# A change to a kernel

A Trainium2 kernel in raw Bass. Each change is traced through the code before it is run; then its result is given, and at the end why.

## The inputs

From the reference program:

~~~python
D_MODEL = 1024
BATCH = 1
SEQ = 128
DEPTH = 1
DEC_BATCH = 1
DEC_SEQ = 1024
PAST_LEN = 128
GRID_W = 64
CHUNK = 128
A_GROUPS = 4
A_GROUP_DIM = 128
A_WIDTH = A_GROUPS * A_GROUP_DIM
MLA_HEADS = 4
QK_NOPE = 128
QK_ROPE = 64
ROPE_DIM = QK_ROPE
V_DIM = 128
Q_RANK = 384
KV_RANK = 256
B_WIDTH = MLA_HEADS * V_DIM
Q_BLOCK = 128
ROPE_THETA = 10000.0
IN_COLS = 2 * A_WIDTH + Q_RANK + KV_RANK + ROPE_DIM
SPLITS = (A_WIDTH, 2 * A_WIDTH, 2 * A_WIDTH + Q_RANK, 2 * A_WIDTH + Q_RANK + KV_RANK)
MIX_WIDTH = A_WIDTH + B_WIDTH
N_KEYS = 128
N_EXPERTS = N_KEYS * N_KEYS
PEER_HEADS = 8
PEER_HALF = 128
PEER_QDIM = 2 * PEER_HALF
PEER_TOPK = 16
PEER_BLOCK = 128
ALPHA = (2.0 * DEPTH) ** 0.25
BETA = (8.0 * DEPTH) ** -0.25
EPS = 1e-6
kernel_name = "hybrid_diffusion_chunkmlp_mla_peer_step"
_drawn_inputs = setup_inputs
def setup_inputs(seed: int = 0) -> dict:
    key = jax.random.key(seed)
    ks = jax.random.split(key, 32)
    f32 = jnp.float32
    nrm = lambda k, shape, s: jax.random.normal(k, shape, f32) * s
    L, D = DEPTH, D_MODEL
    return {
        "x_prompt": nrm(ks[0], (BATCH, SEQ, D), 1.0),
        "x_sample": nrm(ks[1], (DEC_BATCH, DEC_SEQ, D), 1.0),
        "cache_ckv": nrm(ks[2], (DEC_BATCH, L, PAST_LEN, KV_RANK), 1.0),
        "cache_krope": nrm(ks[3], (DEC_BATCH, L, PAST_LEN, ROPE_DIM), 1.0),
        "c": nrm(ks[4], (DEC_BATCH, D), 1.0),
        "c_ctx": nrm(ks[5], (D,), 1.0),
        "w_mod": nrm(ks[6], (L, D, 6 * D), D ** -0.5),
        "b_mod": nrm(ks[7], (L, 6 * D), 0.01),
        "w_in": nrm(ks[8], (L, D, IN_COLS), D ** -0.5),
        "w_s": nrm(ks[9], (L, A_GROUPS, CHUNK, CHUNK), CHUNK ** -0.5),
        "b_s": 1.0 + nrm(ks[10], (L, A_GROUPS, CHUNK), 0.01),
        "g_q": 1.0 + nrm(ks[11], (L, Q_RANK), 0.01),
        "w_qb": nrm(ks[12], (L, Q_RANK, MLA_HEADS * (QK_NOPE + QK_ROPE)), Q_RANK ** -0.5),
        "g_kv": 1.0 + nrm(ks[13], (L, KV_RANK), 0.01),
        "w_kvb": nrm(ks[14], (L, KV_RANK, MLA_HEADS * (QK_NOPE + V_DIM)), KV_RANK ** -0.5),
        "w_o": nrm(ks[15], (L, MIX_WIDTH, D), BETA * MIX_WIDTH ** -0.5),
        "ln1_g": 1.0 + nrm(ks[16], (L, D), 0.01),
        "ln1_b": nrm(ks[17], (L, D), 0.01),
        "w_pq": nrm(ks[18], (L, D, PEER_HEADS * PEER_QDIM), D ** -0.5),
        "sub_keys": nrm(ks[19], (L, PEER_HEADS, 2, N_KEYS, PEER_HALF), PEER_HALF ** -0.5),
        "u_tab": nrm(ks[20], (L, N_EXPERTS, D), D ** -0.5),
        "v_tab": nrm(ks[21], (L, N_EXPERTS, D), BETA),
        "ln2_g": 1.0 + nrm(ks[22], (L, D), 0.01),
        "ln2_b": nrm(ks[23], (L, D), 0.01),
    }
def setup_inputs(seed=0):
    import zlib
    import numpy as np
    out = dict(_drawn_inputs(seed))
    spreads = {}
    factors = {'cache_ckv': 4.936,
     'cache_krope': 6.761,
     'b_s': 6.266,
     'g_q': 8.0,
     'g_kv': 5.393,
     'ln2_g': 5.634,
     'ln2_b': 5.816}
    for name, (base, spread) in spreads.items():
        noise = np.random.default_rng([zlib.crc32(name.encode()), seed]).standard_normal(out[name].shape)
        drawn = base * np.exp(spread * noise) if base else spread * noise
        out[name] = __import__('jax').numpy.asarray(drawn.astype(out[name].dtype))
    for name, factor in factors.items():
        out[name] = (out[name] * factor).astype(out[name].dtype)
    return out
~~~

## The kernel

This version passes the check below. Parts that the changes do not touch are left out, as marked.

~~~python
import math
from contextlib import ExitStack
import numpy as np
import concourse.bass as bass
from concourse import mybir
F32 = mybir.dt.float32
F32R = mybir.dt.float32r
BF16 = mybir.dt.bfloat16
U32 = mybir.dt.uint32
ALU = mybir.AluOpType
ACT = mybir.ActivationFunctionType
AX = mybir.AxisListType
P = 128
D = 1024
DK = D // P
SEQ, DEC, PAST = 128, 1024, 128
T = SEQ + DEC
NT = T // P
G, GD = 4, 128
# ... lines 20 to 29 left out
PH, NKEY, TOPK = 8, 128, 16
HS = 2 * PH
PAIRS = PH * TOPK
# ... lines 33 to 38 left out
TB = 32
CB = CW // TB
UB = 4
U = 8
# ... lines 43 to 46 left out
class Count:
    def __init__(self, eng, sem):
        self.eng, self.sem, self.n = eng, sem, 0
        eng.sem_inc(sem, 1)
        eng.sem_clear(sem)
    def step(self, ins):
        self.n += 1
        ins.then_inc(self.sem, 1)
        self.eng.wait_ge(self.sem, self.n)
class Chain:
    def __init__(self, eng, sem):
        self.eng, self.sem, self.n = eng, sem, 0
    def step(self, ins):
        self.n += 1
        ins.then_inc(self.sem, 1)
        self.eng.wait_ge(self.sem, self.n)
def build(nc, a):
    es = ExitStack()
    used = set()
    def sb(stack, name, shape, dt=F32):
        return stack.enter_context(nc.sbuf_tensor(name, shape, dt))
    def sem(name):
        assert name not in used
        used.add(name)
        return es.enter_context(nc.semaphore(name))
    with es:
# ... lines 73 to 75 left out
        PS = [es.enter_context(nc.psum_tensor(f"bank{b}", [P, 512], F32)) for b in range(8)]
# ... lines 77 to 82 left out
        h2T = big[:, 0:DK * T].rearrange("p (i k t) -> p i k t", i=NT, k=DK)
# ... lines 84 to 99 left out
def mixer_inputs(nc, a, sb, sem, PS, ident, modc, sp1, silu, bmod, aoT, boT, qT, qrT, krT, kT, vv):
    with ExitStack() as c:
# ... lines 102 to 148 left out
        trl, tra, trq, qlT_ready, ao_ev, q_ev, k_ev, v_ev, qr_ready, qr_ev = (sem(f"a_{n}") for n in (
            "trl", "tra", "trq", "qlT", "ao", "qev", "kev", "vev", "qr", "qrev"))
        q_mm, k_mm, v_mm, r_mm = sem("a_qmm"), sem("a_kmm"), sem("a_vmm"), sem("a_rmm")
        stored = sem("a_stored")
        nw = 12
        with nc.Block() as block:
# ... lines 155 to 170 left out
            def _(pool):
                pool.memset(ident[:, :], 0.0).then_inc(id0, 1)
                pool.wait_ge(id0, 1)
                pool.affine_select(out=ident[:, :], in_=ident[:, :], compare_op=ALU.not_equal, fill=1.0,
                                   base=0, pattern=[[-1, P]], channel_multiplier=1).then_inc(id1, 1)
                pool.wait_ge(id1, 1)
            def rotate(dve, out, ps, heads):
                for half in range(2):
                    for part in range(heads):
# ... lines 180 to 182 left out
                        ins = dve.tensor_tensor(o[:, :, half, :], x[:, :, 1 - half, :], w[:, :, half, :], ALU.mult)
                return ins
            def dve_tile(dve, i, m):
                ch = Count(dve, chain)
# ... lines 187 to 209 left out
                else:
# ... lines 211 to 213 left out
                    for half in range(2):
                        ins = dve.tensor_tensor(kr[:, half, :], t1[:, 0:ROPE], t2[:, 0:ROPE], ALU.add)
# ... lines 216 to 225 left out
                for g in range(G):
                    sl = slice(g * GD, (g + 1) * GD)
                    ins = dve.scalar_tensor_tensor(aout[:, sl], PS[4][:, sl], b_s[:, g:g + 1], u[:, sl],
# ... lines 229 to 241 left out
            def _(dve):
# ... lines 243 to 248 left out
                dve.tensor_scalar(sp1[:, 0, :, :], modc[:, DK:2 * DK, :], 1.0, None, ALU.add).then_inc(mod_ready, 1)
# ... lines 250 to 259 left out
            def act_tile(act, i, slot, first=False, last=False):
# ... lines 261 to 276 left out
                key = 0 if first else i * P + P
                act.wait_ge(q_mm, i + 1)
                act.activation(qT[:, :, bass.ds(i * P, P)], PS[5][:, :].rearrange("p (h t) -> p h t", h=H),
                               ACT.Copy).then_inc(q_ev, 1)
                act.wait_ge(k_mm, i + 2)
                act.activation(kT[:, :, bass.ds(key, P)], PS[7][:, :].rearrange("p (h t) -> p h t", h=H),
                               ACT.Copy).then_inc(k_ev, 1)
                act.wait_ge(v_mm, i + 2)
                row = 0 if first else i + 1
                act.activation(vv[:, row, :], PS[6][:, :], ACT.Copy).then_inc(v_ev, 1)
                act.wait_ge(tra, i + 1)
                act.activation(aoT[:, :, bass.ds(i * P, P)], PS[5][:, :].rearrange("p (g t) -> p g t", g=G),
                               ACT.Copy).then_inc(ao_ev, 1)
                act.wait_ge(trq, i + 1)
                act.activation(qrT[:, :, bass.ds(i * P, P)], PS[7][:, 0:2 * P].rearrange("p (h t) -> p h t", h=2),
                               ACT.Copy).then_inc(qr_ev, 1)
            @block.scalar
            def _(act):
# ... lines 295 to 307 left out
                act.activation(kT[:, :, P:2 * P], PS[7][:, :].rearrange("p (h t) -> p h t", h=H),
                               ACT.Copy).then_inc(k_ev, 1)
                act.wait_ge(v_mm, 1)
                act.activation(vv[:, 1, :], PS[6][:, :], ACT.Copy).then_inc(v_ev, 1)
# ... lines 312 to 344 left out
            def finish(pe, i):
# ... lines 346 to 367 left out
                mm.then_inc(q_mm, 1)
# ... lines 369 to 375 left out
                pe.wait_ge(q_ev, i + 1)
# ... lines 377 to 412 left out
def attention(nc, a, sb, sem, PS, ident, modc, sp1, silu, bmod, boT, qT, qrT, krT, kT, vv):
    with ExitStack() as c:
# ... lines 415 to 431 left out
        with nc.Block() as block:
# ... lines 433 to 444 left out
            def scores(pe, h, n, nkeys, key0):
                half = (h % 2) * ROPE
                for b in range((nkeys + CW - 1) // CW):
                    if not (isinstance(n, int) and n == 0):
                        pe.wait_ge(e_ready, n * 3 - 2 + b)
                    w = width(b, nkeys)
                    ks = slice(key0 + b * CW, key0 + b * CW + w)
                    pe.matmul(PS[b][:, 0:w], qc[:, h, :], kT[:, h, ks], start=True, stop=False)
                    mm = pe.matmul(PS[b][:, 0:w], qrc[half:half + ROPE, h // 2, :], krT[half:half + ROPE, ks],
                                   start=False, stop=True)
                    mm.then_inc(s_ready, inc(nkeys))
# ... lines 456 to 500 left out
            def dve_tile(dve, i, nkeys):
# ... lines 502 to 506 left out
                for h in range(H):
# ... lines 508 to 513 left out
                    dve.reduce_max(mx[:, t:t + 1], part[:, t, 0:nb_], AX.X).then_inc(m_ready, 1)
                    dve.wait_ge(m_ready, n + 1)
                    dve.tensor_scalar(nb[:, t:t + 1], mx[:, t:t + 1], -SCALE, None, ALU.mult).then_inc(b_ready, 1)
# ... lines 517 to 525 left out
                    dve.reduce_sum(sm[:, t:t + 1], sums[:, t, 0:nb_], AX.X).then_inc(r_sum, 1)
# ... lines 527 to 530 left out
                    dve.tensor_scalar(on[:, t, :], PS[6][:, 0:VD], ri[:, t:t + 1], None, ALU.mult).then_inc(n_ready, 1)
            @block.vector
            def _(dve):
# ... lines 534 to 538 left out
                dve.tensor_tensor(modc[:, J0:, :], PS[7][:, 0:8 * DK].rearrange("p (j c) -> p j c", c=2), bc,
                                  ALU.add).then_inc(m_made, 1)
                dve.wait_ge(m_made, 1)
                dve.tensor_scalar(sp1[:, 1, :, :], modc[:, 4 * DK:5 * DK, :], 1.0, None,
                                  ALU.add).then_inc(mod_ready, 1)
                dve.wait_ge(mod_ready, 1)
            def act_tile(act, i, nkeys):
                nb_ = (nkeys + CW - 1) // CW
                for h in range(H):
# ... lines 548 to 553 left out
                    if nkeys == NKS:
                        act.wait_ge(t_ready, n * 3 + 2)
                        act.wait_ge(t_ev, n * 3 + 1)
                        act.activation(prT[:, t, CW:2 * CW], PS[4][:, 0:CW], ACT.Copy).then_inc(t_ev, 1)
                    act.wait_ge(o_ev, n + 1)
                    act.activation(boT[:, h, bass.ds(i * P, P)], PS[6][:, 0:P], ACT.Copy).then_inc(bo_ev, 1)
# ... lines 560 to 564 left out
def residual_one(nc, a, sb, sem, PS, ident, modc, sp1, aoT, boT, big, x1_dram, gate_dram):
    with ExitStack() as c:
# ... lines 567 to 587 left out
        with nc.Block() as block:
            @block.sync
            def _(sp):
# ... lines 591 to 599 left out
                sp.wait_ge(x1_ready, NT)
                sp.dma_start(x1_dram[T - P:T, :], x1[:, :]).then_inc(st1, 16)
                sp.wait_ge(st1, NT * 16)
# ... lines 603 to 663 left out
            def dve_tile(dve, i, m, last=False):
                ch = Count(dve, chain)
# ... lines 666 to 668 left out
                for n in range(2):
                    sl = slice(n * 512, (n + 1) * 512)
                    ins = dve.tensor_tensor(r[:, sl], gate[:, m, sl], PS[n][:, :], ALU.mult)
# ... lines 672 to 674 left out
                dve.scalar_tensor_tensor(y[:, :], xt[:, :], ALPHA, r[:, :], ALU.mult, ALU.add).then_inc(xa_ready, 1)
# ... lines 676 to 680 left out
                dve.tensor_scalar(ve[:, :], mv[:, 1:2], EPS, None, ALU.add).then_inc(ve_ready, 1)
# ... lines 682 to 687 left out
                dve.tensor_tensor(x1[:, :], y[:, :], ln_b[:, :], ALU.add).then_inc(x1_ready, 1)
# ... lines 689 to 700 left out
def gate_rows(at, before, gate, gcol, ones, modc, ident, PS, g_col, g_mm, g_ev):
# ... lines 702 to 710 left out
    def act_part(act):
        for q in range(2 * DK // 4):
            act.wait_ge(g_mm, n0 + 4 * q + 4)
            m, half = divmod(q, 2)
            act.activation(gate[:, m, half * 512:(half + 1) * 512], PS[7][:, :], ACT.Copy).then_inc(g_ev, 1)
    def dve_part(dve):
        for n in range(2 * DK):
            m, k = divmod(n, DK)
            if n0 + n >= 2:
                dve.wait_ge(g_mm, n0 + n - 1)
            dve.tensor_scalar(gcol[:, n % 2, :], ones[:, :], modc[:, at + k, m:m + 1], None,
                              ALU.mult).then_inc(g_col, 1)
# ... lines 723 to 741 stand in the diff
        ri = sb(c, "rir", [P, PH])
        out = sb(c, "out", [P, 2, 3, PAIRS])
# ... lines 744 to 775 stand in the diff
                for k in range(2):
                    sp.wait_ge(st_out[k], len(DT) * P // TB // 2 * 16)
            @block.gpsimd
            def _(pool):
                pool.iota(k16[:, :, :], pattern=[[1, TOPK], [0, TOPK]], base=0, channel_multiplier=0,
# ... lines 781 to 809 stand in the diff
                        pe.wait_ge(h2n_ev, n)
                    for k in range(DK):
                        mm = pe.transpose(PS[4 + k // 4][:, (k % 4) * P:(k % 4 + 1) * P], h2T[:, i, k, :], ident[:, :])
                    mm.then_inc(h2n_mm, 1)
                def turn(i):
                    d = DT.index(i)
                    pe.wait_ge(o_ready, i + 1)
                    if d:
                        pe.wait_ge(idx_ev, d)
                    for w in range(3):
                        mm = pe.transpose(PS[7][:, w * P:(w + 1) * P], out[:, i % 2, w, :], ident[:, :])
                    mm.then_inc(idx_mm, 1)
                def scatter(i):
# ... lines 823 to 829 stand in the diff
                            if f == 0:
                                pe.wait_ge(h2n_ev, NS)
                            if f >= 3:
                                pe.wait_ge(st_ev, f - 2)
                            for t in range(U // 2):
                                k = e * (U // 2) + t
                                mm = pe.matmul(PS[4 + f % 3][:, t * P:(t + 1) * P], cb[:, n % 2, k, :],
                                               ra[:, n % 2, k, :], start=True, stop=True)
                            mm.then_inc(sc_mm, 1)
# ... lines 839 to 843 left out
                ahead(1)
                for i in range(NT):
                    if i in DT:
                        turn(i)
                    if i - 1 in DT:
                        scatter(i - 1)
                    if i + 2 < NT:
                        ahead(i + 2)
# ... lines 852 to 868 stand in the diff
                    act.activation(h2T[:, i, 0:4, :], PS[4][:, :].rearrange("p (k c) -> p k c", k=4), ACT.Copy)
                    act.activation(h2T[:, i, 4:8, :], PS[5][:, :].rearrange("p (k c) -> p k c", k=4),
                                   ACT.Copy).then_inc(h2n_ev, 1)
                def exps(i):
                    act.wait_ge(e_in, i + 1)
                    act.activation(ex[:, :, :], fs[:, :, :], ACT.Exp).then_inc(e_out, 1)
                def turn(i):
# ... lines 876 to 882 stand in the diff
                    block_no = n // BU
                    if block_no >= 2 and n % BU == 0:
                        act.wait_ge(st_out[block_no % 2], (block_no // 2) * 16)
                    for e in range(2):
                        f = 2 * n + e
                        act.wait_ge(sc_mm, f + 1)
                        at = (n % BU) * U + e * (U // 2)
                        act.activation(wbuf[:, block_no % 2, :, at:at + U // 2].rearrange("p i t -> p t i"),
                                       PS[4 + f % 3][:, :].rearrange("p (t i) -> p t i", t=U // 2),
                                       ACT.Copy).then_inc(st_ev, 1)
                def scatter(i):
                    d = DT.index(i)
                    act.wait_ge(idx_ev, d + 1)
                    for x in range(NU):
                        n = d * NU + x
# ... lines 898 to 906 stand in the diff
                            staged(n - 1)
                    staged(d * NU + NU - 1)
                def ahead(i):
                    lists(i)
                    if i in STILES:
                        natural(STILES.index(i))
# ... lines 913 to 918 stand in the diff
                    if i - 1 in DT:
                        scatter(i - 1)
                    if i + 2 < NT:
                        ahead(i + 2)
                scatter(NT - 1)
# ... lines 924 to 934 stand in the diff
                    for half in range(2):
                        sl = slice(half * 8, half * 8 + 8)
                        for l in range(HS):
                            ins = dve.max(top[:, l, sl], s[:, b, l, :])
                        ch.step(ins)
                        for l in range(HS):
                            ins = dve.max_index(ti[:, l, sl], top[:, l, sl], s[:, b, l, :])
                        if half == 0:
                            ch.step(ins)
                            for l in range(HS):
                                ins = dve.match_replace(s[:, b, l, :], top[:, l, sl], s[:, b, l, :], LOW)
                            ch.step(ins)
                    ins.then_inc(listed, 1)
                    dve.wait_ge(listed, i + 1)
                def heads(i):
                    b = i % 2
# ... lines 951 to 973 stand in the diff
                    dve.tensor_scalar(ab[:, 0, :, :], fp[:, :, :], 4, None, ALU.logical_shift_right)
                    ch.step(dve.tensor_scalar(ab[:, 1, :, :], fp[:, :, :], TOPK - 1, None, ALU.bitwise_and))
                    dve.tensor_tensor(fs[:, :, :], fs[:, :, :],
# ... lines 977 to 993 stand in the diff
                    share = gS[:, STILES.index(i), :] if i in STILES else out[:, b, 2, :]
                    ins = dve.tensor_tensor(share.rearrange("p (h k) -> p h k", h=PH), ex[:, :, :],
                                            ri[:, :].rearrange("p (h o) -> p h o", o=1).to_broadcast([P, PH, TOPK]),
                                            ALU.mult)
                    if i in STILES:
                        ins = dve.scalar_tensor_tensor(ids[:, STILES.index(i), :], out[:, b, 0, :], float(NKEY),
                                                       out[:, b, 1, :], ALU.mult, ALU.add)
                    ins.then_inc(o_ready, 1)
                    dve.wait_ge(o_ready, i + 1)
                def scatter(i):
                    d = DT.index(i)
                    dve.wait_ge(idx_ev, d + 1)
                    for x in range(NU):
                        n = d * NU + x
                        if n >= 2:
# ... lines 1009 to 1021 stand in the diff
                    if i - 1 in DT:
                        scatter(i - 1)
                scatter(NT - 1)
def experts(nc, a, sb, sem, PS, big, h2T, ids, gS, x1_dram, g_dram, gate_dram):
    NEt = NE // P
    ND = len(DENSE)
    GT = ND * NEt
# ... lines 1029 to 1034 left out
    with ExitStack() as c:
# ... lines 1036 to 1078 left out
        with nc.Block() as block:
            @block.sync
            def _(sp):
# ... lines 1082 to 1126 left out
                sp.wait_ge(y_out, NT * 16)
            @block.gpsimd
            def _(pool):
                def gather(k):
                    if k >= R:
                        pool.wait_ge(v_done, k - R + 1)
                    pool.indirect_dma_start(
                        out=ring[:, k % R, :], out_offset=None, in_=a["uv"],
                        in_offset=bass.IndirectOffsetOnAxis(ap=ids[:, k // P, k % P:k % P + 1], axis=0)).then_inc(
                            ring_in[k % R], 16)
                def norm(n):
                    y = r_of(n)
                    pool.wait_ge(n_ready, n + 1)
                    pool.tensor_tensor(y, y, ln_g, ALU.mult).then_inc(y_mul, 1)
                    pool.wait_ge(y_mul, n + 1)
                    pool.tensor_tensor(y, y, ln_b, ALU.add).then_inc(y_ready, 1)
# ... lines 1143 to 1190 left out
            def gelu_pair(act, b):
                act.wait_ge(u_dot, 2 * b + 2)
                at = slice(2 * b % 8, 2 * b % 8 + 2)
                act.activation(gl[:, at], av[:, at], ACT.Gelu).then_inc(s_gelu, 1)
# ... lines 1195 to 1198 left out
            def _(act):
                def split_h(n):
# ... lines 1201 to 1203 left out
                    for half in range(2):
                        ks = slice(4 * half, 4 * half + 4)
                        act.activation(hR[:, ks, :].rearrange("p k (t c) -> p k t c", t=CT),
                                       h2T[:, i:i + CT, ks, :].rearrange("p t k c -> p k t c"),
                                       ACT.Copy).then_inc(h_r, 1)
                split_h(0)
                for g in range(-3, GT):
# ... lines 1211 to 1213 left out
                    if 0 <= x < GT:
# ... lines 1215 to 1217 left out
                        act.activation(cR[:, x % 2, :], ga[:, x % 2, :], ACT.Copy).then_inc(c_r, 1)
                    x = g + 1
                    if 0 <= x < GT:
# ... lines 1221 to 1223 left out
                        act.activation(vR[:, x % 2, :], vw[:, x % 2, :], ACT.Copy).then_inc(v_r, 1)
# ... lines 1225 to 1227 left out
                    if x < GT:
# ... lines 1229 to 1231 left out
                        act.activation(uR[:, x % 2, :, :], uw[:, x % 2, :, :], ACT.Copy).then_inc(u_r, 1)
# ... lines 1233 to 1243 left out
            def _(dve):
                ch = Chain(dve, chain)
                def split_h(n):
                    i = DENSE[n][0]
                    for half in range(2):
                        ks = slice(4 * half, 4 * half + 4)
                        dve.wait_ge(h_r, 2 * n + half + 1)
                        dve.tensor_tensor(hL[:, ks, :].rearrange("p k (t c) -> p k t c", t=CT),
                                          h2T[:, i:i + CT, ks, :].rearrange("p t k c -> p k t c"),
                                          hR[:, ks, :].bitcast(F32).rearrange("p k (t c) -> p k t c", t=CT),
                                          ALU.subtract).then_inc(h_l, 1)
                def dot_pair(b):
                    for k in (2 * b, 2 * b + 1):
                        dve.wait_ge(ring_in[k % R], (k // R + 1) * 16)
                        dve.tensor_tensor_reduce(out=ring[:, k % R, 0:D], in0=ring[:, k % R, 0:D],
                                                 in1=whole(STILES[k // P]), scale=1.0, scalar=0.0, op0=ALU.mult,
                                                 op1=ALU.add, accum_out=av[:, k % 8:k % 8 + 1]).then_inc(u_dot, 1)
                def add_pair(b):
                    at = slice(2 * b % 8, 2 * b % 8 + 2)
                    t, j = divmod(2 * b, P)
                    dve.wait_ge(s_gelu, b + 1)
                    dve.tensor_tensor(cs[:, at], gl[:, at], gS[:, t, j:j + 2], ALU.mult).then_inc(c_mul, 1)
                    dve.wait_ge(c_mul, b + 1)
                    for k in (2 * b, 2 * b + 1):
                        one = cs[:, k % 8:k % 8 + 1]
                        if k % P == 0:
                            dve.tensor_scalar(accS[:, t, :], ring[:, k % R, D:2 * D], one, None,
                                              ALU.mult).then_inc(v_done, 1)
                        else:
                            dve.wait_ge(v_done, k)
                            dve.scalar_tensor_tensor(accS[:, t, :], ring[:, k % R, D:2 * D], one, accS[:, t, :],
                                                     ALU.mult, ALU.add).then_inc(v_done, 1)
                def read_sums(n):
# ... lines 1277 to 1280 left out
                    for t in range(CT):
                        for half in range(2):
                            sl = slice(half * 512, (half + 1) * 512)
                            ins = dve.tensor_tensor(rD[t][:, sl], gate_1[:, sl], ACC[2 * t + half][:, :], ALU.mult)
                    ins.then_inc(acc_read, 1)
                    dve.wait_ge(acc_read, n + 1)
                def norm_in(n):
# ... lines 1288 to 1292 left out
                    dve.scalar_tensor_tensor(y, x1_of(n), ALPHA, y, ALU.mult, ALU.add).then_inc(x1_used, 1)
# ... lines 1294 to 1298 left out
                    dve.tensor_scalar(ve[:, :], mv[:, 1:2], EPS, None, ALU.add).then_inc(ve_ready, 1)
                def norm_out(n):
# ... lines 1301 to 1303 left out
                    dve.tensor_scalar(y, y, mv[:, 0:1], rs[:, 0:1], ALU.subtract, ALU.mult).then_inc(n_ready, 1)
                    dve.wait_ge(n_ready, n + 1)
                split_h(0)
                for g in range(-3, GT):
# ... lines 1308 to 1315 left out
                    if 0 <= x < GT:
                        dve.wait_ge(c_r, x + 1)
                        dve.tensor_tensor(cL[:, x % 2, :], ga[:, x % 2, :], cR[:, x % 2, :].bitcast(F32),
                                          ALU.subtract).then_inc(c_l, 1)
                        dve.wait_ge(v_r, x + 1)
                        dve.tensor_tensor(vL[:, x % 2, :], vw[:, x % 2, :], vR[:, x % 2, :].bitcast(F32),
                                          ALU.subtract).then_inc(v_l, 1)
                    x = g + 3
                    if x < GT:
                        dve.wait_ge(u_r, x + 1)
                        dve.tensor_tensor(uL[:, x % 2, :, :], uw[:, x % 2, :, :], uR[:, x % 2, :, :].bitcast(F32),
                                          ALU.subtract).then_inc(u_l, 1)
# ... lines 1328 to 1330 left out
                    if 0 <= x < GT:
# ... lines 1332 to 1335 left out
                        dve.tensor_tensor(gv, gv, gw[:, x // UB % 2, :, x % UB, :], ALU.mult).then_inc(c_f, 1)
# ... lines 1337 to 1345 left out
def kernel(x_prompt, x_sample, cache_ckv, cache_krope, c, c_ctx, w_mod, b_mod, w_in, w_s, b_s,
# ... lines 1347 to 1366 left out
    arrays = {
        "x": x,
        "xT": x.reshape(NT, P, DK, P).transpose(0, 3, 2, 1),
        "cond": np.stack([n["c_ctx"].reshape(DK, P), n["c"].reshape(DK, P)], -1).transpose(1, 0, 2),
        "w_mod": n["w_mod"][0].reshape(DK, P, 6 * DK, P).transpose(2, 1, 0, 3),
        "b_mod": n["b_mod"][0].reshape(6 * DK, P).T,
# ... lines 1373 to 1375 left out
        "g_q": n["g_q"][0].reshape(QK, P).T,
        "g_kv": every_row(n["g_kv"][0]),
        "w_qn": rows(wqb[:, :, :NOPE].reshape(QR, -1), QK),
        "w_qr": rows(wqb[:, :, NOPE:].reshape(QR, -1), QK),
        "w_kn": rows(wkvb[:, :, :NOPE].reshape(KVR, -1), KK),
        "w_v": rows(wkvb[:, :, NOPE:].reshape(KVR, -1), KK),
        "cckT": rows(n["cache_ckv"][0, 0].T, KK),
        "ckrT": n["cache_krope"][0, 0].T,
        "rot": table,
# ... lines 1385 to 1391 stand in the diff
        "v": n["v_tab"][0].reshape(NE // P, P, D),
        "ln2_g": every_row(n["ln2_g"][0]),
        "ln2_b": every_row(n["ln2_b"][0]),
    }
    nc = bacc.Bacc("TRN2", target_bir_lowering=False, num_devices=1)
    ins, aps = {}, {}
    for name, v in arrays.items():
        v = np.ascontiguousarray(v)
# ... lines 1400 to 1408 left out
~~~

## The check

Each version is built for the chip and then run in the instruction-level simulator with its race detector on. The run must end, and the outputs must be finite and agree with the reference within bounds. A version can fail by a data race, a semaphore race, a deadlock, NaN or inf, wrong values, a read of memory that it has not written, or a refusal by the build. The simulator fills memory that was never written with NaN and refuses most reads of bytes that still belong to an earlier tile.

## Change 1, to the kernel above

~~~diff
--- before.py
+++ after.py
@@ -723,19 +723,24 @@
         dve.wait_ge(g_ev, q0 + 4)
     return pe_part, act_part, dve_part
 def routing(nc, a, sb, sem, PS, ident, h2T, ids, gS, g_dram):
+    CAND = PAIRS + 8
     with ExitStack() as c:
-        wp = sb(c, "wp", [P, DK, HS * NKEY])
+        wpq = sb(c, "wpq", [P, 3, 4, DK, P])
         wbuf = sb(c, "wbuf", [P, 2, NKEY, TB])
         sub = sb(c, "sub", [P, HS, NKEY])
+        qs = sb(c, "qs", [P, 2, 4, P])
         s = sb(c, "s", [P, 2, HS, NKEY])
         top = sb(c, "top", [P, HS, TOPK])
         ti = sb(c, "ti", [P, HS, TOPK], U32)
         itb = sb(c, "itb", [P, HS, TOPK], BF16)
-        cand = sb(c, "cand", [P, PH, TOPK, TOPK])
+        cand = sb(c, "cand", [P, PH, CAND])
         fs = sb(c, "fs", [P, PH, TOPK])
         fp = sb(c, "fp", [P, PH, TOPK], U32)
         ab = sb(c, "ab", [P, 2, PH, TOPK], U32)
         abb = sb(c, "abb", [P, 2, PH, TOPK], BF16)
+        low = sb(c, "low", [P, PH, TOPK], BF16)
+        key = sb(c, "key", [P, HS, TOPK, TOPK], BF16)
+        eq = sb(c, "eq", [P, HS, TOPK, TOPK], BF16)
         k16 = sb(c, "k16", [P, TOPK, TOPK], BF16)
         ex = sb(c, "ex", [P, PH, TOPK])
         sm = sb(c, "smr", [P, PH])
@@ -744,32 +749,35 @@
         idxb = sb(c, "idxb", [P, 2, 2, P], BF16)
         wf = sb(c, "wf", [P, 2, P])
         iob = sb(c, "iob", [P, P], BF16)
+        iox = sb(c, "iox", [P, P, U], BF16)
         ra = sb(c, "ra", [P, 2, U, P])
-        e2 = sb(c, "e2", [P, 2, U, P], BF16)
+        e2 = sb(c, "e2", [P, 2, P, U], BF16)
         cb = sb(c, "cb", [P, 2, U, P])
-        wg = wbuf[:, :, :, :].rearrange("p b i t -> p b (i t)").rearrange("p b (l d) -> p b l d", l=4)
-        eqf = cand[:, :, :, :].rearrange("p h k s -> p (h k s)")
-        eq = eqf[:, 0:PH * TOPK * TOPK // 2].bitcast(BF16).rearrange("p (h k s) -> p h k s", h=PH, k=TOPK)
-        pick = eqf[:, PH * TOPK * TOPK // 2:].bitcast(BF16).rearrange("p (h k s) -> p h k s", h=PH, k=TOPK)
-        wq_in = [sem(f"r_wq{k}") for k in range(2)]
+        wq_in = [sem(f"r_wq{k}") for k in range(3)]
         sub_in, const = sem("r_sub"), sem("r_const")
-        wp_mm, wp_a, wp_d = sem("r_wpmm"), sem("r_wpa"), sem("r_wpd")
+        q_mm, q_ev, key_in, key_out = sem("r_qmm"), sem("r_qev"), sem("r_keyin"), sem("r_keyout")
         s_mm, s_ev, listed, chain = sem("r_smm"), sem("r_sev"), sem("r_listed"), sem("r_chain")
         h2n_mm, h2n_ev = sem("r_h2nmm"), sem("r_h2nev")
         e_in, e_out, o_ready, idx_mm, idx_ev = (sem(f"r_{n}") for n in ("ein", "eout", "o", "idxmm", "idxev"))
-        hot, cb_ready, sc_mm, st_ev = (sem(f"r_{n}") for n in ("hot", "cb", "scmm", "stev"))
+        hot, row_ready, cb_ready, sc_mm, st_ev = (sem(f"r_{n}") for n in ("hot", "row", "cb", "scmm", "stev"))
         st_out = [sem(f"r_stout{k}") for k in range(2)]
         DT = [i for i in range(NT) if i not in STILES]
         NU = P // U
         BU = TB // U
+        UD = 3
         with nc.Block() as block:
             @block.sync
             def _(sp):
                 sp.dma_start(sub[:, :, :], a["sub"]).then_inc(sub_in, 16)
-                for q in range(4):
-                    if q >= 2:
-                        sp.wait_ge(wp_mm, (q - 1) * DK)
-                    sp.dma_start(wg[:, q % 2, :, :], a["w_pqT"][q, :, :, :]).then_inc(wq_in[q % 2], 16)
+                def load_w(n):
+                    if n >= 3:
+                        sp.wait_ge(q_mm, n - 2)
+                    sp.dma_start(wpq[:, n % 3, :, :, :], a["w_pq"][n % 4, :, :, :, :]).then_inc(wq_in[n % 3], 16)
+                for n in range(4 * DT[0] + 8):
+                    load_w(n)
+                for b in range(len(DT) * P // TB):
+                    if 4 * DT[0] + 8 + b < 4 * NT:
+                        load_w(4 * DT[0] + 8 + b)
                 for b in range(len(DT) * P // TB):
                     sp.wait_ge(st_ev, 2 * BU * (b + 1))
                     sp.dma_start(g_dram[b, :, :, :], wbuf[:, b % 2, :, :]).then_inc(st_out[b % 2], 16)
@@ -781,29 +789,37 @@
                           allow_small_or_imprecise_dtypes=True).then_inc(const, 1)
                 pool.iota(iob[:, :], pattern=[[1, P]], base=0, channel_multiplier=0,
                           allow_small_or_imprecise_dtypes=True).then_inc(const, 1)
+                pool.iota(iox[:, :, :], pattern=[[1, P], [0, U]], base=0, channel_multiplier=0,
+                          allow_small_or_imprecise_dtypes=True).then_inc(const, 1)
             @block.tensor
             def _(pe):
-                pe.wait_ge(sub_in, 16)
-                for f in range(4 * DK):
-                    q, k = divmod(f, DK)
-                    if k == 0:
-                        pe.wait_ge(wq_in[q % 2], (q // 2 + 1) * 16)
-                    if f >= 8:
-                        pe.wait_ge(wp_d if f % 2 else wp_a, (f - 8) // 2 + 1)
+                def queries(i, g):
+                    n = 4 * i + g
+                    pe.wait_ge(wq_in[n % 3], (n // 3 + 1) * 16)
+                    if n >= 2:
+                        pe.wait_ge(q_ev, n - 1)
                     for l in range(4):
-                        mm = pe.matmul(PS[f % 8][:, l * NKEY:(l + 1) * NKEY], wg[:, q % 2, l, k * P:(k + 1) * P],
-                                       sub[:, 4 * q + l, :], start=True, stop=True)
-                    mm.then_inc(wp_mm, 1)
-                pe.wait_ge(wp_a, 2 * DK)
-                pe.wait_ge(wp_d, 2 * DK)
+                        for k in range(DK):
+                            mm = pe.matmul(PS[n % 2][:, l * P:(l + 1) * P], wpq[:, n % 3, l, k, :], h2T[:, i, k, :],
+                                           start=(k == 0), stop=(k == DK - 1))
+                    mm.then_inc(q_mm, 1)
+                def scores(i, g):
+                    n = 4 * i + g
+                    if n == 0:
+                        pe.wait_ge(sub_in, 16)
+                    pe.wait_ge(q_ev, n + 1)
+                    if n >= 2:
+                        pe.wait_ge(s_ev, n - 1)
+                    for l in range(4):
+                        mm = pe.matmul(PS[2 + n % 2][:, l * NKEY:(l + 1) * NKEY], qs[:, n % 2, l, :],
+                                       sub[:, 4 * g + l, :], start=True, stop=True)
+                    mm.then_inc(s_mm, 1)
                 def lists(i):
-                    for q in range(4):
-                        if i:
-                            pe.wait_ge(s_ev, (i - 1) * 4 + q + 1)
-                        for k in range(DK):
-                            mm = pe.matmul(PS[q][:, :], h2T[:, i, k, :], wp[:, k, q * 512:(q + 1) * 512],
-                                           start=(k == 0), stop=(k == DK - 1))
-                        mm.then_inc(s_mm, 1)
+                    queries(i, 0)
+                    for g in range(4):
+                        if g < 3:
+                            queries(i, g + 1)
+                        scores(i, g)
                 def natural(n):
                     i = STILES[n]
                     if n:
@@ -823,7 +839,7 @@
                     d = DT.index(i)
                     for x in range(NU):
                         n = d * NU + x
-                        pe.wait_ge(hot, n + 1)
+                        pe.wait_ge(row_ready, n + 1)
                         pe.wait_ge(cb_ready, n + 1)
                         for e in range(2):
                             f = 2 * n + e
@@ -852,17 +868,28 @@
                 scatter(NT - 1)
             @block.scalar
             def _(act):
-                for f in range(0, 4 * DK, 2):
-                    q, k = divmod(f, DK)
-                    act.wait_ge(wp_mm, f + 1)
-                    act.activation(wp[:, k, q * 512:(q + 1) * 512], PS[f % 8][:, :], ACT.Copy).then_inc(wp_a, 1)
                 def lists(i):
-                    if i >= 2:
-                        act.wait_ge(listed, i - 1)
-                    for q in range(4):
-                        act.wait_ge(s_mm, i * 4 + q + 1)
-                        act.activation(s[:, i % 2, 4 * q:4 * q + 4, :],
-                                       PS[q][:, :].rearrange("p (l k) -> p l k", l=4), ACT.Copy).then_inc(s_ev, 1)
+                    for g in range(4):
+                        n = 4 * i + g
+                        act.wait_ge(q_mm, n + 1)
+                        if n >= 2:
+                            act.wait_ge(s_mm, n - 1)
+                        act.activation(qs[:, n % 2, :, :], PS[n % 2][:, :].rearrange("p (l t) -> p l t", l=4),
+                                       ACT.Copy).then_inc(q_ev, 1)
+                        if g == 0 and i >= 2:
+                            act.wait_ge(listed, i - 1)
+                        if g:
+                            evict(n - 1)
+                    evict(4 * i + 3)
+                def evict(n):
+                    i, g = divmod(n, 4)
+                    act.wait_ge(s_mm, n + 1)
+                    act.activation(s[:, i % 2, 4 * g:4 * g + 4, :],
+                                   PS[2 + n % 2][:, :].rearrange("p (l k) -> p l k", l=4), ACT.Copy).then_inc(s_ev, 1)
+                def spread(i):
+                    act.wait_ge(key_in, i + 1)
+                    act.activation(key[:, :, :, :], itb[:, :, :].rearrange("p l (k o) -> p l k o", o=1).to_broadcast(
+                        [P, HS, TOPK, TOPK]), ACT.Copy).then_inc(key_out, 1)
                 def natural(n):
                     i = STILES[n]
                     act.wait_ge(h2n_mm, n + 1)
@@ -876,7 +903,7 @@
                     d = DT.index(i)
                     act.wait_ge(idx_mm, d + 1)
                     if d >= 2:
-                        act.wait_ge(hot, NU * (d - 1))
+                        act.wait_ge(row_ready, NU * (d - 1))
                     act.activation(idxb[:, d % 2, :, :], PS[7][:, 0:2 * P].rearrange("p (w t) -> p w t", w=2), ACT.Copy)
                     act.activation(wf[:, d % 2, :], PS[7][:, 2 * P:3 * P], ACT.Copy).then_inc(idx_ev, 1)
                 def staged(n):
@@ -898,9 +925,9 @@
                         act.wait_ge(hot, n + 1)
                         if n >= 2:
                             act.wait_ge(sc_mm, 2 * (n - 1))
-                        for k in range(U):
+                        for k in range(UD, U):
                             tok = x * U + k
-                            ins = act.activation(cb[:, n % 2, k, :], e2[:, n % 2, k, :], ACT.Copy,
+                            ins = act.activation(cb[:, n % 2, k, :], e2[:, n % 2, :, k], ACT.Copy,
                                                  scale=wf[:, d % 2, tok:tok + 1])
                         ins.then_inc(cb_ready, 1)
                         if x:
@@ -913,6 +940,7 @@
                 ahead(0)
                 ahead(1)
                 for i in range(NT):
+                    spread(i)
                     exps(i)
                     if i in DT:
                         turn(i)
@@ -924,11 +952,7 @@
             @block.vector
             def _(dve):
                 ch = Chain(dve, chain)
-                dve.wait_ge(const, 2)
-                for f in range(1, 4 * DK, 2):
-                    q, k = divmod(f, DK)
-                    dve.wait_ge(wp_mm, f + 1)
-                    dve.tensor_copy(wp[:, k, q * 512:(q + 1) * 512], PS[f % 8][:, :]).then_inc(wp_d, 1)
+                dve.wait_ge(const, 3)
                 def lists(i):
                     b = i % 2
                     dve.wait_ge(s_ev, 4 * i + 4)
@@ -951,23 +975,27 @@
                     if i - 2 in DT:
                         dve.wait_ge(idx_mm, DT.index(i - 2) + 1)
                     pair = top[:, :, :].rearrange("p (h w) k -> p h w k", w=2)
-                    dve.tensor_copy(itb[:, :, :], ti[:, :, :])
-                    ch.step(dve.tensor_tensor(
-                        cand[:, :, :, :],
-                        pair[:, :, 0, :].rearrange("p h (a o) -> p h a o", o=1).to_broadcast([P, PH, TOPK, TOPK]),
-                        pair[:, :, 1, :].rearrange("p h (o b) -> p h o b", o=1).to_broadcast([P, PH, TOPK, TOPK]),
-                        ALU.add))
+                    if i:
+                        dve.wait_ge(key_out, i)
+                    dve.tensor_copy(itb[:, :, :], ti[:, :, :]).then_inc(key_in, 1)
+                    dve.tensor_tensor(
+                        cand[:, :, 0:PAIRS].rearrange("p h (a b) -> p h a b", b=TOPK),
+                        pair[:, :, 0, 0:8].rearrange("p h (a o) -> p h a o", o=1).to_broadcast([P, PH, 8, TOPK]),
+                        pair[:, :, 1, :].rearrange("p h (o b) -> p h o b", o=1).to_broadcast([P, PH, 8, TOPK]),
+                        ALU.add)
+                    ch.step(dve.tensor_tensor(cand[:, :, PAIRS:CAND], pair[:, :, 0, 8:TOPK],
+                                              pair[:, :, 1, 0:1].to_broadcast([P, PH, 8]), ALU.add))
                     for half in range(2):
                         sl = slice(half * 8, half * 8 + 8)
                         for h in range(PH):
-                            ins = dve.max(fs[:, h, sl], cand[:, h, :, :].rearrange("p a b -> p (a b)"))
+                            ins = dve.max(fs[:, h, sl], cand[:, h, :])
                         ch.step(ins)
                         for h in range(PH):
-                            ins = dve.max_index(fp[:, h, sl], fs[:, h, sl], cand[:, h, :, :].rearrange("p a b -> p (a b)"))
+                            ins = dve.max_index(fp[:, h, sl], fs[:, h, sl], cand[:, h, :])
                         ch.step(ins)
                         if half == 0:
                             for h in range(PH):
-                                flat = cand[:, h, :, :].rearrange("p a b -> p (a b)")
+                                flat = cand[:, h, :]
                                 ins = dve.match_replace(flat, fs[:, h, sl], flat, LOW)
                             ch.step(ins)
                     dve.tensor_copy(sm[:, :], fs[:, :, 0])
@@ -977,17 +1005,26 @@
                                       sm[:, :].rearrange("p (h o) -> p h o", o=1).to_broadcast([P, PH, TOPK]),
                                       ALU.subtract).then_inc(e_in, 1)
                     ch.step(dve.tensor_copy(abb[:, :, :, :], ab[:, :, :, :]))
+                    ch.step(dve.scalar_tensor_tensor(low[:, :, :], abb[:, 0, :, :], 8.0, abb[:, 1, :, :],
+                                                     ALU.is_ge, ALU.mult))
+                    dve.tensor_tensor(abb[:, 0, :, :], abb[:, 0, :, :], low[:, :, :], ALU.add)
+                    ch.step(dve.tensor_tensor(abb[:, 1, :, :], abb[:, 1, :, :], low[:, :, :], ALU.subtract))
+                    eqw = eq[:, :, :, :].rearrange("p (h w) k s -> p h w k s", w=2)
                     for w in range(2):
-                        ch.step(dve.tensor_tensor(
-                            eq, k16[:, :, :].rearrange("p (o k) s -> p o k s", o=1).to_broadcast([P, PH, TOPK, TOPK]),
+                        ins = dve.tensor_tensor(
+                            eqw[:, :, w, :, :],
+                            k16[:, :, :].rearrange("p (o k) s -> p o k s", o=1).to_broadcast([P, PH, TOPK, TOPK]),
                             abb[:, w, :, :].rearrange("p h (o s) -> p h o s", o=1).to_broadcast([P, PH, TOPK, TOPK]),
-                            ALU.is_equal))
-                        key = itb[:, :, :].rearrange("p (h w) k -> p h w k", w=2)[:, :, w, :]
-                        ch.step(dve.tensor_tensor(
-                            pick, eq, key.rearrange("p h (k o) -> p h k o", o=1).to_broadcast([P, PH, TOPK, TOPK]),
-                            ALU.mult))
-                        ch.step(dve.tensor_reduce(out[:, b, w, :].rearrange("p (h s) -> p h s", h=PH),
-                                                  pick.rearrange("p h k s -> p h s k"), axis=AX.X, op=ALU.add))
+                            ALU.is_equal)
+                    ch.step(ins)
+                    dve.wait_ge(key_out, i + 1)
+                    ch.step(dve.tensor_tensor(eq[:, :, :, :], eq[:, :, :, :], key[:, :, :, :], ALU.mult))
+                    for n in (8, 4, 2):
+                        ch.step(dve.tensor_tensor(eq[:, :, 0:n, :], eq[:, :, 0:n, :], eq[:, :, n:2 * n, :], ALU.add))
+                    for w in range(2):
+                        ins = dve.tensor_tensor(out[:, b, w, :].rearrange("p (h s) -> p h s", h=PH),
+                                                eqw[:, :, w, 0, :], eqw[:, :, w, 1, :], ALU.add)
+                    ch.step(ins)
                     dve.wait_ge(e_out, i + 1)
                     ch.step(dve.tensor_reduce(sm[:, :], ex[:, :, :], axis=AX.X, op=ALU.add))
                     ch.step(dve.reciprocal(ri[:, :], sm[:, :]))
@@ -1009,13 +1046,17 @@
                             dve.wait_ge(sc_mm, 2 * (n - 1))
                             dve.wait_ge(cb_ready, n - 1)
                         at = idxb[:, d % 2, :, x * U:(x + 1) * U]
-                        io = iob[:, :].rearrange("p (o k) -> p o k", o=1).to_broadcast([P, U, P])
-                        dve.tensor_tensor(e2[:, n % 2, :, :], io,
-                                          at[:, 1, :].rearrange("p (t o) -> p t o", o=1).to_broadcast([P, U, P]),
+                        dve.tensor_tensor(e2[:, n % 2, :, :], iox[:, :, :],
+                                          at[:, 1, :].rearrange("p (o t) -> p o t", o=1).to_broadcast([P, P, U]),
+                                          ALU.is_equal).then_inc(hot, 1)
+                        dve.tensor_tensor(ra[:, n % 2, :, :],
+                                          iob[:, :].rearrange("p (o k) -> p o k", o=1).to_broadcast([P, U, P]),
+                                          at[:, 0, :].rearrange("p (t o) -> p t o", o=1).to_broadcast([P, U, P]),
                                           ALU.is_equal)
-                        dve.tensor_tensor(ra[:, n % 2, :, :], io,
-                                          at[:, 0, :].rearrange("p (t o) -> p t o", o=1).to_broadcast([P, U, P]),
-                                          ALU.is_equal).then_inc(hot, 1)
+                        dve.wait_ge(hot, n + 1)
+                        dve.tensor_tensor(cb[:, n % 2, 0:UD, :], e2[:, n % 2, :, 0:UD].rearrange("p k t -> p t k"),
+                                          wf[:, d % 2, x * U:x * U + UD].rearrange("p (t o) -> p t o", o=1).to_broadcast(
+                                              [P, UD, P]), ALU.mult).then_inc(row_ready, 1)
                 for i in range(NT):
                     lists(i)
                     heads(i)
@@ -1385,7 +1426,7 @@
         "w_o": rows(n["w_o"][0], DK),
         "ln1_g": every_row(n["ln1_g"][0]),
         "ln1_b": every_row(n["ln1_b"][0]),
-        "w_pqT": n["w_pq"][0].reshape(D, 4, 4, P).transpose(1, 3, 2, 0),
+        "w_pq": n["w_pq"][0].reshape(DK, P, 4, 4, P).transpose(2, 1, 3, 0, 4),
         "sub": n["sub_keys"][0].reshape(HS, NKEY, P).transpose(2, 0, 1),
         "uv": np.concatenate([n["u_tab"][0], n["v_tab"][0]], axis=1),
         "u": n["u_tab"][0].reshape(NE // P, P, DK, P).transpose(0, 3, 2, 1),
~~~

### Trace

1. The diff, hunk by hunk.
- Declarations: `wp` becomes the three-slot `wpq`. `qs`, `low`, `key`, `eq` and `iox` are new, `cand` shrinks to 136 per head, and `e2` is laid out [P, U]. The `wp_*` semaphores go; `q_mm`, `q_ev`, `key_in`, `key_out` and `row_ready` come.
- sync: a `load_w` loop, then a second load loop, both ahead of the store loop.
- gpsimd: iota into `iox`, third `const` increment.
- tensor: `queries` in banks 0 and 1, `scores` in banks 2 and 3; scatter waits on `row_ready`.
- scalar: `lists`, `evict`, `spread`; `turn` waits on `row_ready`; `cb` only for k in 3..7.
- vector: pruned candidates, key lookup by a halving tree, `cb` rows 0..2.
- host: `w_pq` relaid.

2. Space. `wp` was 65,536 bytes a partition and `wpq` is 3*4*8*128*4 = 49,152. `qs` adds 4,096, `key` and `eq` 16,384 together, `iox` 2,048, `low` 256; `cand` falls from 8,192 to 4,352. The net growth is 2,560 bytes. The total includes buffers on left-out lines and cannot be formed.

3. Weight layout. `w_pq` reshaped (DK, P, 4, 4, P) and transposed (2,1,3,0,4) is [g, p, l, k, d]. A slot is [P, 4, DK, P], the stationary operand is [contraction p, d], and the result is [d, token], which `qs` keeps for the score matmul against `sub` [d, list, key]. Shapes agree.

4. Does the PE/ACT handshake in `lists` close? PE runs q0, q1, s0, q2, s1, q3, s2, s3. q2 waits `q_ev` 1, which ACT gives after q0. s0 waits `q_ev` 1. ACT at n=2 waits `s_mm` 1, and s0 precedes q2 on PE. s2 waits `s_ev` 1, given by `evict(0)` in ACT's g=1 trip. At n=4, q4 waits `q_ev` 3. Banks and `qs` slots alternate under these waits, so no cycle lies here. Groups within a bank run one after another, so clearing the bits harms no open partial sum.

5. Candidates. Positions 0..127 are a<8 with all b; 128..135 are a=8..15 with b=0. Position 130 decodes as a=8, b=2; `low` = 2 gives a=10, b=0. A pair with a>=8 and b>=1 has at least 18 pairs not below it, so it is not needed for the best 16. The set is sufficient.

6. Lookup. `eq` is one-hot over k, multiplied by `key`; halves 8, 4, 2 and a last sum of rows 0 and 1 give the index, an integer at most 127, exact in bf16. `key` is overwritten by `spread(i)` only after `key_in` i+1, which DVE issues after the stepped reads of tile i-1. `itb` is rewritten only after `key_out` i. Ordered both ways.

7. Scatter operands. `hot` now covers `e2`; ACT reads it after `hot` n+1. DVE waits `hot` n+1 before reading `e2` itself. `ra` is issued between them on the same strict FIFO and `row_ready` comes after it. `cb` is guarded by `sc_mm` 2(n-1), `wf` by `row_ready` NU*(d-1) in ACT's `turn`. Rows 0..2 and 3..7 are disjoint, and PE waits on both semaphores.

8. sync order. `load_w(n)` waits `q_mm` >= n-2. The added lines are two complete loops: `for n in range(4 * DT[0] + 8)` and `for b in range(len(DT) * P // TB)` with only `load_w` in its body. The store loop with `sp.wait_ge(st_ev, 2 * BU * (b + 1))` starts afterwards. Can every load be issued before any store? Load 35 (4*NT = 36) needs `q_mm` 33, i.e. `queries(8, 0)`, which PE issues in `ahead(8)` at i=6, after `scatter(5)`.

9. What does scatter need? ACT's `staged`: `if block_no >= 2 and n % BU == 0: act.wait_ge(st_out[block_no % 2], (block_no // 2) * 16)`. NU=16 and BU=4, so one tile has four blocks, and n=8 (block 2) needs `st_out[0]` 16, the store of block 0. That store stands behind all the loads on SP.

10. First scattered tile d0 = DT[0]. PE runs `scatter(d0)` at i=d0+1, having done `ahead` up to tile d0+2, so `q_mm` = 4*(d0+3) = 4*d0+12. The loads then pass up to n = 4*d0+14. All 36 pass only if d0 >= 6. The definition of `STILES` is left out, so d0 has to be bounded by printed lines.

11. Attention counts three blocks per 1,152 keys (`n * 3 - 2 + b`), so CW is probably 384 and CT 3. `pe.wait_ge(h2n_ev, NS)` at f=0 needs all of `STILES` within tiles up to d0+2, and `scatter(NT - 1)` puts tile 8 in DT. With dense groups of three, d0 is 3 (two groups) or 6 (one group). `GT = ND * NEt`, `DENSE[n][0]` and `split_h(n)` are written for several groups, so d0=3 is the likelier.

12. d0=3 by hand. Loads 0..19 pass in the first loop. Before `scatter(3)` at i=4, `q_mm` is 24, so loads reach n=26. Load 27 waits for `q_mm` 25, in `ahead(6)`, behind `scatter(3)` on PE. ACT stages n=0..7 (`st_ev` 16) and at n=8 waits `st_out[0]` 16. PE then stops at f=18, needing `st_ev` 16 to go on and 17 for f=19. SP never reaches block 0's store. The cycle SP -> PE -> ACT -> SP is closed on every schedule.

13. Weighing. Data paths, values and buffer reuse hold on the printed lines. The hoisted load loop is the only fault, and it is certain for any d0 below 6. Only a single dense group, d0=6, would escape. The forecast is a deadlock in the first scattered tile.

Verdict before the run: it deadlocks (chance of passing: 10 in 100).

### Result

The version deadlocked.

~~~text
DeadlockException: Deadlock detected!
simulate(): machine quiescent with 21 timeline(s) still parked — deadlock:
  Core 0: PE waits for ACT, ACT waits for SP, SP waits for PE.
  The program has branches, so an instruction said to be still to come may never run.
  Core 0: PE is stuck at I-3578 (Matmult, kernel.py:852): r_stev (Sem203) is 16 and must be >= 17. ACT I-5376 (Activation, kernel.py:917) would add 1, but comes 1 instruction after I-5375, where ACT is stuck; 175 more instructions would add to it.
  Core 0: ACT is stuck at I-5375 (EventSemaphore, just before kernel.py:917): r_stout0 (Sem204) is 0 and must be >= 16. SP I-2416 (DMACopy, kernel.py:783) would add 16, but comes 9 instructions after I-2398, where SP is stuck; 11 more instructions would add to it.
  Core 0: SP is stuck at I-2398 (DMACopy, kernel.py:775): r_qmm (Sem184) is 24 and must be >= 25. PE I-3687 (Matmult, kernel.py:803) would add 1, but comes 90 instructions after I-3578, where PE is stuck; 11 more instructions would add to it.
  Core 0: PL is stuck at I-8581 (EventSemaphore, just after kernel.py:792): barrier_Pool_Activation_PE_DVE_SP_gather (Sem96) is 0 and must be >= 4. SP I-8578 (Drain, just b
~~~

## Trying a fix

Steps 8, 9 and 12 found it: SP at load 27 needs `r_qmm` 25 against 24, PE needs `r_stev` 17 against 16, ACT needs `r_stout0` 16 against 0. The repair interleaves loads and stores; issuing 24 loads first covers the `ahead(5)` preceding `scatter(3)`.

~~~diff
--- before.py
+++ after.py
@@ -774,10 +774,9 @@
                         sp.wait_ge(q_mm, n - 2)
                     sp.dma_start(wpq[:, n % 3, :, :, :], a["w_pq"][n % 4, :, :, :, :]).then_inc(wq_in[n % 3], 16)
-                for n in range(4 * DT[0] + 8):
+                for n in range(4 * DT[0] + 12):
                     load_w(n)
                 for b in range(len(DT) * P // TB):
-                    if 4 * DT[0] + 8 + b < 4 * NT:
-                        load_w(4 * DT[0] + 8 + b)
-                for b in range(len(DT) * P // TB):
+                    if 4 * DT[0] + 12 + b < 4 * NT:
+                        load_w(4 * DT[0] + 12 + b)
                     sp.wait_ge(st_ev, 2 * BU * (b + 1))
                     sp.dma_start(g_dram[b, :, :, :], wbuf[:, b % 2, :, :]).then_inc(st_out[b % 2], 16)
~~~

Loads 24, 25 and 26 need only `q_mm` 24, so stores 0 to 2 are reachable during `scatter(3)`. Load 27 waits for `ahead(6)`, but that scatter needs only stores 0 and 1. Each later tile repeats this with four loads and four stores. Keeping `+ 8` would leave loads 21 to 23 behind store 0. Slot guards and space are unchanged; a race or value fault hidden after the stop remains the main risk. Chance of passing: 88 in 100.

The patched version passed the check.

The run confirms that interleaving ends the deadlock and that the check finds no second fault behind it; the patched version was not run on a chip. It cures the fault. It gives up issuing later loads freely ahead of the stores: load 25 now stands behind store 0. The forecast's "Each later tile repeats this with four loads and four stores" holds only for tiles 4 and 5; load 35 stands before store 11, and later trips only store. The two parts of the patch were not tested apart.

## Why change 1 failed

The deciding rule comes from the code: an engine's waits pass in program order, so a store behind a waiting load cannot free its buffer. Before the change SP issued only four weight DMAs, and PE finished every product that used them before the first `lists`; no load waited for work behind a scatter. A chip would hang as well (not run).

The trace in hindsight. The forecast was right, by the real cause: steps 8 to 12, with 12 deciding.

Step 12 is false in "PE then stops at f=18": f = 18 needs `st_ev` 16, which it has; PE stops at f = 19, needing 17.

Steps 10 and 11 rested on left-out definitions, and d0 = 3 was a guess from the group size. The message settles it: `r_qmm` stands at 24, and by step 10 it is 4*d0 + 12 before the first scattered tile, so d0 = 3. `r_stout0` has 1 + 11 = 12 increments to come, so there are 24 blocks, six tiles in DT and three in `STILES`.

The growth of 2,560 bytes in step 2 recounts correctly. The bound of the first loop, `4 * DT[0] + 8`, decides nothing in the failed version, where the second loop goes on with the next loads before any store; it had to be raised once loads and stores were interleaved.

To carry over. When loads and stores share one issuing queue and each waits on compute progress, find the first load that needs work behind a buffer's reuse, and check that the store freeing that buffer is issued before it. Check too that loads needed before the first store's condition are ahead of that store.
